# A change to a kernel

A Trainium2 kernel in Tile. Each change is traced through the code before it is run; then its result is given, and at the end why.

## The inputs

From the reference program:

~~~python
D_MODEL = 2048
BATCH = 1
SEQ = 256
DEPTH = 2
HEAD_DIM = 128
HA = 8
GA = 2
RA = HA // GA
HB = 8
WIN = 128
BLK = 128
GRID_W = 64
NA_KH = 8
NA_KW = 16
ROT_DIM = HEAD_DIM // 4
ROPE_THETA = 500000.0
D_FF = 5632
CONV_W = 3
EPS = 1e-6
NEG_INF = -1e30
QA_W = HA * HEAD_DIM
KA_W = GA * HEAD_DIM
QB_W = HB * HEAD_DIM
IN_SIZES = (QA_W, KA_W, KA_W, QB_W, QB_W, QB_W, D_MODEL, D_MODEL)
IN_COLS = QA_W + 2 * KA_W + 3 * QB_W + 2 * D_MODEL
kernel_name = "hybrid_window_gqa_neighbourhood_convffn_adaln"
_drawn_inputs = setup_inputs
def setup_inputs(seed: int = 0) -> dict:
    key = jax.random.key(seed)
    ks = jax.random.split(key, 22)
    def nrm(k, shape, scale):
        return jax.random.normal(k, shape, jnp.float32) * scale
    L, D = DEPTH, D_MODEL
    return {
        "x": nrm(ks[0], (BATCH, SEQ, D), 1.0),
        "c": nrm(ks[1], (BATCH, D), 1.0),
        "ada_w": nrm(ks[2], (L, D, 6 * D), 0.5 * D ** -0.5),
        "ada_b": nrm(ks[3], (L, 6 * D), 0.02),
        "norm_mix": 1.0 + nrm(ks[4], (L, D), 0.05),
        "norm_ffn": 1.0 + nrm(ks[5], (L, D), 0.05),
        "w_in": nrm(ks[6], (L, D, IN_COLS), D ** -0.5),
        "qn_a": 1.0 + nrm(ks[7], (L, HEAD_DIM), 0.05),
        "kn_a": 1.0 + nrm(ks[8], (L, HEAD_DIM), 0.05),
        "qn_b": 1.0 + nrm(ks[9], (L, HEAD_DIM), 0.05),
        "kn_b": 1.0 + nrm(ks[10], (L, HEAD_DIM), 0.05),
        "sink_a": nrm(ks[11], (L, HA), 1.0),
        "rel_bias_b": nrm(ks[12], (L, HB, 2 * NA_KH - 1, 2 * NA_KW - 1), 0.5),
        "w_proj_a": nrm(ks[13], (L, QA_W, D), QA_W ** -0.5),
        "w_proj_b": nrm(ks[14], (L, QB_W, D), QB_W ** -0.5),
        "w_out": nrm(ks[15], (L, D, D), D ** -0.5),
        "w_up": nrm(ks[16], (L, D, 2 * D_FF), D ** -0.5),
        "conv_w": nrm(ks[17], (L, CONV_W, 2 * D_FF), CONV_W ** -0.5),
        "conv_b": nrm(ks[18], (L, 2 * D_FF), 0.02),
        "w_down": nrm(ks[19], (L, D_FF, D), D_FF ** -0.5),
    }
def setup_inputs(seed=0):
    import zlib
    import numpy as np
    out = dict(_drawn_inputs(seed))
    spreads = {}
    factors = {'norm_mix': 8.0,
     'qn_a': 8.0,
     'kn_a': 8.0,
     'qn_b': 8.0,
     'kn_b': 8.0,
     'sink_a': 8.0,
     'conv_b': 7.016}
    for name, (base, spread) in spreads.items():
        noise = np.random.default_rng([zlib.crc32(name.encode()), seed]).standard_normal(out[name].shape)
        drawn = base * np.exp(spread * noise) if base else spread * noise
        out[name] = __import__('jax').numpy.asarray(drawn.astype(out[name].dtype))
    for name, factor in factors.items():
        out[name] = (out[name] * factor).astype(out[name].dtype)
    return out
~~~

## The kernel

This version passes the check below. Parts that the changes do not touch are left out, as marked.

~~~python
from collections import deque
from contextlib import ExitStack, nullcontext
import concourse.bass as bass
import concourse.tile as tile
from concourse import mybir
from concourse._compat import with_exitstack
from concourse.masks import make_identity
F32 = mybir.dt.float32
F32R = mybir.dt.float32r
AF = mybir.ActivationFunctionType
ALU = mybir.AluOpType
AX = mybir.AxisListType
P = 128
L = 2
D = 2048
S = 256
KC = D // P
HEAD = 128
HA, GA, HB = 8, 2, 8
ROT = HEAD // 4
HALF = ROT // 2
FF = 5632
FC = FF // P
EPS = 1e-6
# ... lines 25 to 38 stand in the diff
        parts.append(([range(a, e) for a, e in zip(at, ends)], range(gat, gend)))
        at, gat = ends, gend
    return parts
FIRST_TURN = 3
OUT_TURNS = [range(0, FIRST_TURN)] + [[mo] for mo in range(FIRST_TURN, KC)]
ADA_PLAN_0 = [(38, 32), (58, 48), (76, 66), (84, 70), (98, 80), (108, 80), (231, 143)]
ADA_PLAN_1 = [(8, 143), (76, 166), (84, 168), (99, 176), (108, 176), (128, 184), (142, 192)]
FIRST_RATE = [1.1, 0.85, 0.7]
ENDING = 15
WARM_IN = [8, 12, 6]
OWN = {2: "o", 3: "o", 4: "b1"}
AHEAD = 2
LATE = 3
BARE = [8, 12]
# ... lines 53 to 58 stand in the diff
ADA_ORDER = [i for part in ADA_ORDER for i in part]
def block_stream(l):
    seq = []
    bare = BARE[0] if l else 0
    if l:
        for kc in range(KC):
            seq += [("w_in", kc, GATE_A // P + mo) for mo in range(SIDE)]
        for mo in range(SIDE, bare):
            seq += [("w_in", kc, GATE_A // P + mo) for kc in range(KC)]
    for parts, gates in k_parts(l):
        for g, part in zip(QKV_GROUPS, parts):
            for kc in part:
                seq += [("w_in", kc, g // P + j) for j in range(4)]
        for mo in range(bare, KC):
            seq += [("w_in", kc, GATE_A // P + mo) for kc in gates]
    for mo in range(KC):
        seq += [("w_proj_a", kc, mo) for kc in range(HA)]
    for mo in range(KC):
        seq += [("w_in", kc, GATE_B // P + mo) for kc in range(KC)]
    for mo in range(KC):
        seq += [("w_proj_b", kc, mo) for kc in range(HB)]
    for mos in OUT_TURNS:
        seq += [("w_out", kc, mo) for kc in range(KC) for mo in mos]
    for gi, chunks in enumerate(FF_GROUPS):
        cols = [c + h * FC for c in chunks for h in range(2)]
        if gi == 0:
            for kc in range(KC):
                seq += [("w_up", kc, m) for m in cols[:SIDE]]
            cols = cols[SIDE:]
        for m in cols:
            seq += [("w_up", kc, m) for kc in range(KC)]
        for mos in OUT_TURNS:
            seq += [("w_down", kc, mo) for kc in chunks for mo in mos]
    return seq
OFF, ROW = 48, 64
STREAMS = [block_stream(l) for l in range(L)]
UB = 16
NU = len(STREAMS[0]) // UB
NA = len(ADA_ORDER)
@with_exitstack
def encoder(ctx: ExitStack, tc: tile.TileContext, a: dict, out: bass.AP):
    nc = tc.nc
    pool = lambda name, bufs, **kw: ctx.enter_context(tc.tile_pool(name=name, bufs=bufs, **kw))
    skips = []
    def skip(n, p=None):
        skips.append((p or pool(f"skip{len(skips)}", 1)).tile([P, n // 4], F32, name=f"skip{len(skips)}"))
        nc.vector.memset(skips[-1][:], 0.0)
    const = pool("const", 1)
    lay = pool("lay", 2)
    rawp = pool("raw", 4)
# ... lines 109 to 115 stand in the diff
    ident = const.tile([P, P], F32, name="ident")
    make_identity(nc, ident[:])
    mean = const.tile([P, 1], F32, name="mean")
    nc.vector.memset(mean[:], 1.0 / D)
    mhalf = const.tile([P, 8], F32, name="mhalf")
    nc.vector.memset(mhalf[:], -0.5)
    eps = const.tile([P, 1], F32, name="eps")
    nc.vector.memset(eps[:], EPS)
    def load(src, shape, name, p=const, **kw):
        t = p.tile(shape, F32, name=name, **kw)
        nc.sync.dma_start(t[:], src)
        return t
    cact = const.tile([P, D], F32, name="cact")
    nc.sync.dma_start(cact[:1], a["c"])
    one = sm.tile([1, P], F32, name="one", tag="one", bufs=1)
    nc.vector.memset(one[:], 1.0)
    for i in range(0, D, 512):
        cb = ax.tile([P, 512], F32, name="cb", tag="ax")
        nc.tensor.matmul(cb[:], one[:], cact[:1, i : i + 512], start=True, stop=True)
        nc.scalar.activation(out=cact[:, i : i + 512], in_=cb[:], func=AF.Silu)
    x = const.tile([P, KC, S], F32, name="x")
    skip(64, const)
    skip(224)
    sp = pool("s", 1)
    def place(tag, n, dt, name):
        return sp.tile([P, n, S], dt, name=name, tag=tag)
    def chunks_of(p, tag, room, name, n=None):
        n = n or room
        t = p.tile([P, room * 2 * S], F32R, name=name, tag=tag)
        at = [2 * S * k + (ROW - OFF if k == n - 1 < room - 1 else 0) for k in range(n)]
        return [t[:, i : i + 2 * S].rearrange("p (a s) -> p a s", a=2) for i in at]
    def led(name):
        t = hp.tile([P, KC * 2 * S + OFF], F32R, name=name, tag="h")
        at = [0] + [OFF + 2 * S * k for k in range(1, KC)]
        return [t[:, i : i + 2 * S].rearrange("p (a s) -> p a s", a=2) for i in at]
    def paired(dt, name):
        t = ev.tile([P, 2 * S + ROW], dt, name=name, tag="u", bufs=2)
        return t[:, ROW - OFF : ROW - OFF + 2 * S].rearrange("p (a s) -> p a s", a=2)
    mods, amods, nrms, done = {}, {}, {}, {0: 0, 1: 0}
    own = {}
    def ada(l):
        mod = lay.tile([P, 96], F32, name=f"mod{l}", tag="mod")
        ab = load(a["ab"][l], [P, 96], f"ab{l}", lay, tag="ab")
        nrm = load(a["nrm"][l], [P, 2, KC], f"nrm{l}", lay, tag="nrm")
        amod = lay.tile([P, 2, KC], F32, name=f"amod{l}", tag="amod")
        mods[l], amods[l] = mod, amod
        for n, i in enumerate(ADA_ORDER):
            if l == 0 and n in OWN:
# ... lines 164 to 167 left out
                raw = t[:, KC // 2 * k : KC // 2 * (k + 1)].rearrange("p k s -> p (k s)")
            else:
                raw = rawp.tile([P, D], F32, name=f"aw{l}_{n}", tag="raw")
# ... lines 171 to 175 left out
            part, kc = divmod(i, KC)
# ... lines 177 to 184 left out
    class Paced:
# ... lines 186 to 189 left out
        def add(self, gen, rate, late=0.0):
# ... lines 191 to 214 left out
    def unit(l, u):
        raw = rawp.tile([P, UB * P], F32, name=f"w{l}_{u}", tag="raw")
# ... lines 217 to 219 left out
        at = OFF if streamed else 0
# ... lines 221 to 229 left out
    def feature_block(ps, hl, j, act, first, last):
        hi, lo = hl[:, 0, j * P : (j + 1) * P], hl[:, 1, j * P : (j + 1) * P]
        out = ps[:, : act[0].shape[-1]]
        nc.tensor.matmul(out, hi, act[0], start=first, stop=False)
        nc.tensor.matmul(ps[:, :S], hi, act[1], start=False, stop=False)
        nc.tensor.matmul(out, lo, act[0], start=False, stop=last)
    class Stream:
        def __init__(self, l):
            self.l, self.u, self.at = l, 0, UB
            self.halves = None
            self.ahead = deque()
        def prefetch(self, n):
            for _ in range(n):
# ... lines 243 to 246 left out
        def next_block(self):
            if self.at == UB:
# ... lines 249 to 252 left out
                self.u, self.at = self.u + 1, 0
            j = self.at
            self.at += 1
            return self.halves[j // 8], j % 8
        def features(self, acts, evacs, late=None, at={}):
            pss = [mm.tile([P, 512], F32, name=f"ps{self.l}_{self.u}_{self.at}_{m}", tag="mm") for m in range(len(evacs))]
            for i, act in enumerate(acts):
                if late and i == len(acts) - LATE:
                    late()
                if i in at:
                    at[i]()
                for ps in pss:
                    hl, j = self.next_block()
                    feature_block(ps, hl, j, (act[:, 0], act[:, 1]) if not isinstance(act, tuple) else act, i == 0, i == len(acts) - 1)
                    if self.at == UB:
# ... lines 268 to 270 left out
        def tokens(self, h, kcs):
            pss = [mm.tile([P, 512], F32, name=f"ps{self.l}_{self.u}_t{t}", tag="mm") for t in range(2)]
            for kc in kcs:
                for _ in range(4):
                    hl, j = self.next_block()
                j -= 3
                hi, lo = hl[:, 0, j * P : (j + 4) * P], hl[:, 1, j * P : (j + 4) * P]
                for t, ps in enumerate(pss):
                    xh, xl = (h[kc][:, i, t * P : (t + 1) * P] for i in range(2))
                    nc.tensor.matmul(ps[:], xh, hi, start=kc == kcs[0], stop=False)
                    nc.tensor.matmul(ps[:], xh, lo, start=False, stop=False)
                    nc.tensor.matmul(ps[:], xl, hi, start=False, stop=kc == kcs[-1])
# ... lines 283 to 291 stand in the diff
            for _ in range(n):
                tc.keep_in_program_order(nc.tensor.matmul(ps[:, :P], ident[:], ident[:], start=True, stop=True))
    class Squares:
        def __init__(self, name):
# ... lines 296 to 302 stand in the diff
            if mo == KC - 1:
                self.last = sq
        def total(self, i, src):
            for t in range(2):
                tc.keep_in_program_order(
                    nc.tensor.matmul(self.ps[:, i, t : t + 1], src[:, t * P : (t + 1) * P], mean[:], start=True, stop=True)
                )
        def first(self):
            self.total(0, self.acc)
            self.head = sm.tile([P, 2], F32, name="nsa", tag="nsa")
            nc.vector.tensor_scalar(out=self.head[:], in0=self.ps[:, 0], scalar1=EPS, scalar2=None, op0=ALU.add)
    def rsqrt(dst, src, n, k):
        nc.vector.tensor_scalar(out=src, in0=src, scalar1=1.0 / n, scalar2=EPS, op0=ALU.mult, op1=ALU.add)
        nc.gpsimd.tensor_tensor(out=dst, in0=src, in1=mhalf[:, :k], op=ALU.pow)
    def spread(rs, warmth=0):
        rb = ax.tile([P, 512], F32, name="rb", tag="ax")
        for t in range(2):
            tc.keep_in_program_order(
                nc.tensor.transpose(rb[:, t * P : (t + 1) * P], rs[:, t : t + 1].broadcast_to([P, P]), ident[:])
            )
        warm(warmth)
        rbs = ev.tile([P, S], F32, name="rbs", tag="sqa", bufs=1)
        nc.scalar.copy(rbs[:], rb[:, :S])
        return rbs
    def roots(ss):
# ... lines 328 to 349 stand in the diff
            if w:
                n, homes = 4, ["a", "b0", "b1", "y0", "y1", "y2"]
            else:
                n, homes = 5, ["a", "b0", "b1"]
            self.half = 320 if w else 288
            self.chunks = []
            for tag in homes + ["qn"]:
                size, k = {"a": (12, n), "b": (12, n), "y": (4, 1), "q": (4, 1)}[tag[0]]
                home, kw = (at, {"bufs": 1}) if tag == "qn" else (sp, {})
                t = home.tile([P, size * S], F32R, name=f"bare{l}_{w}_{tag}", tag=tag, **kw)
                for i in range(k):
                    off = 2 * self.half * i + (0 if self.chunks else ROW - OFF)
                    c = t[:, off : off + 2 * self.half].rearrange("p (a s) -> p a s", a=2)
                    self.chunks.append((c[:, 0, : S + 2], c[:, 1, :S]))
            assert len(self.chunks) == KC
        def add(self, kc):
            need(self.l, 48 * self.w + 2 * kc + 2)
# ... lines 367 to 376 stand in the diff
            self.sums.total(1, self.sums.last)
            ss = sm.tile([P, 2], F32, name="nss", tag="nss")
            nc.vector.tensor_tensor(out=ss[:], in0=self.sums.head[:], in1=self.sums.ps[:, 1], op=ALU.add)
            self.rs = roots(ss)
        def roots(self):
            self.rbs = spread(self.rs)
            self.h = led(f"h{self.l}_{self.w}")
            self.steps = normed(self.l, self.w, self.h, self.rbs)
# ... lines 385 to 395 stand in the diff
        n = heads * HEAD
        ss = sm.tile([P, 8], F32, name="qss", tag="qss")
        for t, ps in enumerate(pss):
            sq = at.tile([P, 512], F32, name="qsq", tag="qsq", bufs=1)
            nc.scalar.activation(out=sq[:, :n], in_=ps[:, cols : cols + n], func=AF.Square)
            nc.vector.tensor_reduce(
                out=ss[:, t * heads : (t + 1) * heads], in_=sq[:, :n].rearrange("p (h d) -> p h d", d=HEAD), axis=AX.X, op=ALU.add
            )
        rs = sm.tile([P, 8], F32, name="qrs", tag="qrs")
        rsqrt(rs[:, : 2 * heads], ss[:, : 2 * heads], HEAD, 2 * heads)
        def norm():
            qn = at.tile([P, 2, 4, HEAD], F32, name="qn", tag="qn", bufs=1)
            for t, ps in enumerate(pss):
                nc.vector.tensor_tensor(
                    out=qn[:, t, :heads],
                    in0=ps[:, cols : cols + n].rearrange("p (h d) -> p h d", d=HEAD),
                    in1=rs[:, t * heads : (t + 1) * heads].unsqueeze(2).broadcast_to([P, heads, HEAD]),
                    op=ALU.mult,
                )
            if rot is not None:
                x1, x2 = qn[:, :, :heads, :HALF], qn[:, :, :heads, HALF:ROT]
                tab = [rot[:, i].unsqueeze(2).broadcast_to([P, 2, heads, HALF]) for i in range(4)]
                tm = []
                for i in range(2):
                    z = ev.tile([P, S], F32, name=f"rt{i}", tag="z")
                    z = z[:].rearrange("p (i t h d) -> p i t h d", i=2, t=2, h=4)
                    tm += [z[:, 0, :, :heads], z[:, 1, :, :heads]]
                for i, src in enumerate((x1, x2, x2, x1)):
                    nc.vector.tensor_tensor(out=tm[i], in0=src, in1=tab[i], op=ALU.mult)
                nc.vector.tensor_tensor(out=x1, in0=tm[0], in1=tm[1], op=ALU.subtract)
                nc.vector.tensor_tensor(out=x2, in0=tm[2], in1=tm[3], op=ALU.add)
            bg.defer(lambda: turn(qn))
        def turn(qn):
            for t in range(2):
                ps = ax.tile([P, 4, P], F32, name="qtp", tag="ax")
                for h in range(heads):
                    nc.tensor.transpose(ps[:, h], qn[:, t, h], ident[:])
                nc.scalar.activation(
                    out=dst[:, :, t * P : (t + 1) * P], in_=ps[:, :heads], func=AF.Identity, scale=gain
# ... lines 435 to 437 left out
    def attend(qT, kT, v, mask, scale, sink, o):
        sc = ax.tile([P, 2, S], F32, name="sc", tag="ax")
        for t in range(2):
            nc.tensor.matmul(sc[:, t], qT[:, t * P : (t + 1) * P], kT, start=True, stop=True)
        p = at.tile([P, 2, S], F32, name="p", tag="p")
        m = sm.tile([P, 2], F32, name="m", tag="m")
        for t in range(2):
            nc.vector.tensor_tensor_reduce(
                out=p[:, t], in0=sc[:, t], in1=mask[:, t], scale=scale, scalar=-3.0e38 if sink is None else sink,
                op0=ALU.add, op1=ALU.max, accum_out=m[:, t : t + 1],
            )
        nm = sm.tile([P, 2], F32, name="nm", tag="nm")
        nc.vector.tensor_scalar(out=nm[:], in0=m[:], scalar1=-1.0, scalar2=None, op0=ALU.mult)
        den = sm.tile([P, 2], F32, name="den", tag="den")
        for t in range(2):
            nc.scalar.activation(out=p[:, t], in_=p[:, t], func=AF.Exp, bias=nm[:, t : t + 1], accum_out=den[:, t : t + 1])
        if sink is not None:
            es = sm.tile([P, 2], F32, name="es", tag="es")
            nc.scalar.activation(out=es[:], in_=nm[:], func=AF.Exp, bias=sink)
            nc.vector.tensor_tensor(out=den[:], in0=den[:], in1=es[:], op=ALU.add)
        ri = sm.tile([P, 2], F32, name="ri", tag="ri")
        nc.vector.reciprocal(out=ri[:], in_=den[:])
# ... lines 460 to 465 stand in the diff
                nc.tensor.transpose(tp[:, k, t * P : (t + 1) * P], p[:, t, k * P : (k + 1) * P], ident[:])
        pT = at.tile([P, 2, S], F32, name="pT", tag="pT", bufs=1)
        nc.scalar.copy(pT[:], tp[:])
        yield
# ... lines 470 to 475 stand in the diff
    def urgent(yes):
        return tc.high_priority() if yes else nullcontext()
    def drain(gen):
        for _ in gen:
            pass
    gens = {0: ada(0), 1: ada(1)}
    def ada_all():
        yield from gens[0]
        yield from gens[1]
    adas = ada_all()
    def plan(l, u):
        corners = (ADA_PLAN_0, ADA_PLAN_1)[l]
        for (u0, n0), (u1, n1) in zip(corners, corners[1:]):
            if u0 <= u <= u1:
                while sum(done.values()) < n0 + (n1 - n0) * (u - u0) // (u1 - u0):
                    next(adas)
# ... lines 492 to 504 stand in the diff
    mean_sq = sm.tile([P, 2], F32, name="ms_in", tag="nsa")
    with tc.high_priority():
        acc = place("y0", 4, F32, "sq_in")
        for i in range(0, KC, 4):
            sq = acc if i == 0 else place(f"y{1 + i // 4 % 2}", 4, F32, f"sq_in{i}")
            if i // 4 % 2:
                nc.vector.tensor_tensor(out=sq[:], in0=x[:, i : i + 4], in1=x[:, i : i + 4], op=ALU.mult)
            else:
                nc.scalar.activation(out=sq[:], in_=x[:, i : i + 4], func=AF.Square)
            if i:
                nc.vector.tensor_tensor(out=acc[:], in0=acc[:], in1=sq[:], op=ALU.add)
        for n in (2, 1):
            nc.vector.tensor_tensor(out=acc[:, :n], in0=acc[:, :n], in1=acc[:, n : 2 * n], op=ALU.add)
        warm(WARM_IN[0])
        ps = ax.tile([P, 2], F32, name="ss_in", tag="ss", bufs=1)
        for t in range(2):
            tc.keep_in_program_order(
                nc.tensor.matmul(ps[:, t : t + 1], acc[:, 0, t * P : (t + 1) * P], mean[:], start=True, stop=True)
            )
# ... lines 524 to 532 stand in the diff
        sink = load(a["sink"][l], [P, HA], f"sink{l}", lay, tag="sink")
        cw = load(a["cw"][l], [P, 2 * FC, 4], f"cw{l}", lay, tag="cw", bufs=1)
        nc.vector.tensor_scalar(out=gains[:, 2:3], in0=gains[:, 2:3], scalar1=SCALE, scalar2=None, op0=ALU.mult)
        rots = []
        for w in range(2):
            rot = lay.tile([P, 4, 2, HALF], F32, name=f"rot{l}_{w}", tag=f"rot{w}")
            for i, (f, g) in enumerate(((0, 0), (1, 1), (0, 1), (1, 0))):
                nc.vector.tensor_tensor(
                    out=rot[:, i], in0=cs[:, f],
                    in1=rg[:, w, g * HALF : (g + 1) * HALF].unsqueeze(1).broadcast_to([P, 2, HALF]), op=ALU.mult,
                )
            rots.append(rot)
        return gains, sink, cw, rots
    for l in range(L):
        st = Stream(l) if l == 0 else nxt
        mod = mods.get(l)
# ... lines 549 to 558 stand in the diff
        ya = place("o", 16, F32, f"ya{l}")
# ... lines 560 to 567 stand in the diff
                st.features(bare.chunks, [bare_gate(mo)])
            bg.finish(bare.steps)
            h = bare.h
        packs = [place("a", 12, F32, f"packA{l}"), place("b0", 12, F32, f"packB{l}_0"), place("b1", 12, F32, f"packB{l}_1")]
        kTa, qTa = packs[0][:, 0:3:2], packs[0][:, 4:12]
        def va(k, g):
            return packs[0][:, 2 * k + 1, g * HEAD : (g + 1) * HEAD]
        ready, heads = [0], [0]
        oA, oB = [], []
        def head_a(i):
            g = i // (HA // GA)
            if i >= 6:
                oA.append(paired(F32R, f"oA{l}_{i}"))
            elif i % 2 == 0:
                o = place(("y0", "y1", "y2")[i // 2], 4, F32R, f"oA{l}_{i}")
                oA.extend((o[:, :2], o[:, 2:]))
            yield
            yield from attend(
                qTa[:, i], kTa[:, g], lambda k: va(k, g), tables[0], SCALE, sink[:, i : i + 1], lambda: oA[i],
            )
# ... lines 588 to 599 stand in the diff
                o = place("a", 12, F32R, f"oB{l}_{hb}")
                oB.extend(o[:, 2 * i : 2 * i + 2] for i in range(6))
            elif hb == 6:
                oB.extend(chunks_of(sp, "b0", 6, f"oB{l}_{hb}", 2))
            return oB[hb]
        def attention():
            todo = [(3, head_a, i) for i in range(HA)] + [(6 + 3 * (i // 4), head_b, i) for i in range(HB)]
            live = []
            while todo or live:
                for head in list(live):
                    if next(head, bg) is bg:
                        live.remove(head)
                        heads[0] += 1
                if todo and ready[0] >= todo[0][0]:
                    live.append(todo[0][1](todo[0][2]))
                    next(live[-1])
                    todo.pop(0)
                yield
        job = attention()
        def attended(n):
            while heads[0] < n:
                next(job)
# ... lines 622 to 628 stand in the diff
            if l == 0:
                bg.pace(job0, FIRST_RATE[pi])
            for g, part in enumerate(groups):
                have_h(part)
                pss = st.tokens(h, part)
                if pi == max(0, len(parts) - 2) and g == 0:
                    gains, sink, cw, rots = small(l)
                dst = packs[g // 3][:, 4 * (g % 3) : 4 * (g % 3) + 4]
                rows = dst.rearrange("p (t a) s -> p t (a s)", t=2)
                if not last or pi > 0:
                    for t, ps in enumerate(pss):
                        if pi == 0:
                            nc.scalar.copy(rows[:, t], ps[:])
                        else:
                            nc.vector.tensor_tensor(out=rows[:, t], in0=ps[:], in1=rows[:, t], op=ALU.add)
                    pss = [rows[:, t] for t in range(2)]
# ... lines 645 to 648 left out
                vcol = {0: GA * HEAD, 4: 0, 7: 0}.get(g)
                if vcol is not None and pi == 0:
                    for t in range(2):
                        nc.scalar.copy(rows[:, t, vcol:], pss[t][:, vcol:])
                if g == 0:
                    qk_rows(pss, GA, rots[1], gains[:, 1:2], kTa, have)
                elif g < 3:
                    qk_rows(pss, 4, rots[0], gains[:, 0:1], dst, have)
                elif vcol is None:
                    qk_rows(pss, 4, None, gains[:, 3:4] if g in (3, 6) else gains[:, 2:3], dst, have)
                else:
                    have()
                if g == 2:
                    bg.add(job, ATT[l])
            have_h(gates)
            for mo in range(BARE[0] if l else 0, KC):
                def gate_a(ps):
                    src = ps
                    if pi > 0:
# ... lines 668 to 681 stand in the diff
        for tag in ("y0", "y1", "y2"):
            t = place(tag, 4, F32, f"gb{l}_{tag}")
            gb += [t[:, i] for i in range(4)]
        for i in range(2):
            t = paired(F32, f"gb{l}_{i}")
# ... lines 687 to 693 stand in the diff
        bg.finish(job)
        merged = led(f"merged{l}")
# ... lines 696 to 704 stand in the diff
            nc.vector.scalar_tensor_tensor(out=x[:, mo], in0=ps, scalar=gt, in1=x[:, mo], op0=ALU.mult, op1=ALU.add)
        sums = Squares(f"ssm{l}")
        bare = Bare(l, 1, sums)
        need(l, 48)
        ms = merged
        def out_evac(mo):
            def evac(ps):
                residual(ps, mo, 2)
                sums.add(mo)
                bare.add(mo)
            return evac
        for mos in OUT_TURNS:
            end = mos[0] == KC - 1
# ... lines 718 to 721 left out
        def conv(ps, ch, u):
            w = cw[:, ch]
            nc.scalar.activation(out=u, in_=ps, func=AF.Identity, scale=w[:, 1:2], bias=w[:, 3:4])
            for j, to, of in ((0, slice(1, S), slice(0, S - 1)), (2, slice(0, S - 1), slice(1, S))):
                nc.vector.scalar_tensor_tensor(
                    out=u[:, to], in0=ps[:, of], scalar=w[:, j : j + 1], in1=u[:, to], op0=ALU.mult, op1=ALU.add
                )
        for gi, chunks in enumerate(FF_GROUPS):
            acts = []
            homes = [(tag, n) for tag, n in (("a", 12), ("b0", 12), ("b1", 12))] if gi % 2 else [("o", 16), ("y0", 4), ("y1", 4), ("y2", 4)]
            def act_of(c):
                while len(acts) <= c - chunks[0]:
                    tag, n = homes.pop(0)
                    acts.extend(chunks_of(sp, tag, n // 2, f"act{l}_{gi}_{tag}", min(n // 2, len(chunks) - len(acts))))
                return acts[c - chunks[0]]
            sil = {}
            def level(ps):
                if ps.shape[-1] == S:
                    return ps
                z, sh = bare.level(ps)
                nc.scalar.activation(out=z[:], in_=z[:], func=AF.Identity, bias=sh[:, :1])
                return z[:]
            def g_evac(ps, c):
                u = sil[c] = paired(F32, "u")
                conv(level(ps), c, u[:, 0])
                nc.scalar.activation(out=u[:, 0], in_=u[:, 0], func=AF.Silu)
            def v_evac(ps, c):
                u = sil.pop(c)
                conv(level(ps), FC + c, u[:, 1])
                nc.vector.tensor_tensor(out=u[:, 1], in0=u[:, 1], in1=u[:, 0], op=ALU.mult)
# ... lines 752 to 755 left out
            for cs in sets:
                fns = [lambda p, e=e, c=c: e(p, c) for c in cs for e in (g_evac, v_evac)]
                src = bare.chunks if gi == 0 and cs[0] < BARE[1] // 2 else bare.h
# ... lines 759 to 791 left out
        if l < L - 1:
            bare = over
def kernel(**inputs):
# ... lines 795 to 800 left out
    for l in range(L):
        views = {m: inp[m][l].reshape(inp[m].shape[1] // P, P, -1, P) for m in mats}
        flat = ws[l]
        for i, (m, kc, mo) in enumerate(block_stream(l)):
# ... lines 805 to 808 left out
    one = np.ones((L, ROT), np.float32)
# ... lines 810 to 819 left out
    cs = np.stack([np.cos(ang), np.sin(ang)], 0).astype(np.float32).reshape(2, 2, P, HALF).transpose(2, 0, 1, 3)
    i = np.arange(S)
    maskA = np.where(np.abs(i[:, None] - i[None, :]) <= 128, 0.0, NEG).astype(np.float32)
    maskA = maskA.reshape(2, P, S).transpose(1, 0, 2)
    rows, col = i // GRID_W, i % GRID_W
# ... lines 825 to 828 left out
    bias = inp["rel_bias_b"][:, :, dr, dc]
    bias[:, :, ~seen] = np.float32(NEG)
    bias = bias.reshape(L, HB, 2, P, S).transpose(0, 1, 3, 2, 4)
# ... lines 832 to 855 left out
~~~

## The check

Each version is built for the chip and then run in the instruction-level simulator with its race detector on. The run must end, and the outputs must be finite and agree with the reference within bounds. A version can fail by a data race, a semaphore race, a deadlock, NaN or inf, wrong values, a read of memory that it has not written, or a refusal by the build. The simulator fills memory that was never written with NaN and refuses most reads of bytes that still belong to an earlier tile. Tile gives a tile its slot at its first write; tiles of one tag take their slots in the order in which the code first writes them, while other ready work may be reordered; a deadlock over slots is found when the kernel is built. The race detector takes semaphore waits and drains, with what follows from them, as order. Queue order serves between TensorE's matmuls and transposes, except in the row-tile case below; on another engine it does not order a compute instruction's write after an earlier compute instruction's read, whatever the distance. It also counts as data races, when nothing orders them, two engines on one PSUM bank and 32-partition quadrant, reads included; two matmuls from different row tiles of one tiling mode into one bank and quadrant; and two Pool instructions in which different Q7 cores both read or both write the same 16 partitions, the cores being counted from each operand's start partition. A wait on an engine's compute instruction covers its earlier compute instructions. Most reads of SBUF or PSUM bytes last written under another tensor's name are refused, padding included.

## Change 1, to the kernel above

~~~diff
--- before.py
+++ after.py
@@ -25,14 +25,23 @@
 NEG = -1e30
 SCALE = HEAD ** -0.5
 GRID_W, NA_KH, NA_KW = 64, 8, 16
+ROWS, BAND = S // GRID_W, NA_KW // 2
+BANDS = GRID_W // BAND
+EDGE = ROWS * BAND
+NEAR = P + EDGE
 QKV_GROUPS = [1024, 0, 512, 2560, 3584, 1536, 3072, 4096, 2048]
 GATE_A, GATE_B = 4608, 6656
 FF_SIZES = [14, 17, 13]
 FF_GROUPS = [list(range(sum(FF_SIZES[:i]), sum(FF_SIZES[: i + 1]))) for i in range(3)]
-K_ENDS = [
-    [([2, 2, 2, 3, 3, 4, 4, 4, 4], 6), ([8, 8, 9, 10, 10, 11, 10, 10, 12], 13), ([KC] * 9, KC)],
-    [([KC] * 9, KC)],
-]
+K_ENDS = [[([2, 2, 2, 3, 3, 4, 4, 4, 4], 6), ([8, 8, 9, 10, 10, 11, 10, 10, 12], 13), ([KC] * 9, KC)], [([KC] * 9, KC)]]
+def natural(z, own=True):
+    if own:
+        return z.rearrange("p (r b c) -> p r b c", r=ROWS, c=BAND)
+    return z.rearrange("p (b r c) -> p r b c", r=ROWS, c=BAND)
+def banded(z, own=True):
+    if own:
+        return z.rearrange("p (b r c) -> p b r c", r=ROWS, c=BAND)
+    return z.rearrange("p (r b c) -> p b r c", r=ROWS, c=BAND)
 def k_parts(l):
     parts, at, gat = [], [0] * len(QKV_GROUPS), 0
     for ends, gend in K_ENDS[l]:
@@ -53,6 +62,13 @@
 SIDE = 4
 SQUARES_AT, ROOTS_AT = 2, 6
 H_RATE = [2.7, 1.7]
+TANH = 0
+LAG = 1
+BIAS_ACT = 0
+XR = 2
+GAP = 0
+PB = 2
+RB = 3
 ATT = [1.288, 0.4]
 ATT_B = [0.21, 0.21]
 ADA_ORDER = [[p * KC + k for k in range(KC) for p in ps] for ps in ((0, 1), (2,), (3, 4), (5,))]
@@ -109,7 +125,7 @@
     hlp = pool("hl", 4)
     hp = pool("h", 1)
     ev = pool("ev", 3)
-    at = pool("at", 2)
+    at = pool("at", PB)
     sm = pool("sm", 3)
     mm = pool("mm", 4, space=bass.MemoryType.PSUM)
     ax = pool("ax", 3, space=bass.MemoryType.PSUM)
@@ -283,9 +299,25 @@
                 if self.at == UB:
                     self.tick()
             return pss
-    def split(dst, src):
-        nc.scalar.copy(dst[:, 0], src)
-        nc.vector.tensor_tensor(out=dst[:, 1], in0=src, in1=dst[:, 0].bitcast(F32), op=ALU.subtract)
+    def split(dst, src, scale=None):
+        if scale is None:
+            nc.scalar.copy(dst[:, 0], src)
+            nc.vector.tensor_tensor(out=dst[:, 1], in0=src, in1=dst[:, 0].bitcast(F32), op=ALU.subtract)
+            return
+        nc.scalar.activation(out=dst[:, 0], in_=src, func=AF.Identity, scale=scale)
+        nc.vector.scalar_tensor_tensor(
+            out=dst[:, 1], in0=src, scalar=scale, in1=dst[:, 0].bitcast(F32), op0=ALU.mult, op1=ALU.subtract
+        )
+    def half_tanh(dst, src, **kw):
+        if not TANH:
+            nc.scalar.activation(out=dst, in_=src, func=AF.Sigmoid, **kw)
+            return
+        nc.scalar.activation(out=dst, in_=src, func=AF.Tanh, scale=0.5, **kw)
+    def gated(dst, half, src):
+        if not TANH:
+            nc.vector.tensor_tensor(out=dst, in0=src, in1=half, op=ALU.mult)
+            return
+        nc.vector.scalar_tensor_tensor(out=dst, in0=half, scalar=1.0, in1=src, op0=ALU.add, op1=ALU.mult)
     def warm(n):
         if n:
             ps = ax.tile([P, 512], F32, name="warm", tag="ax")
@@ -296,7 +328,7 @@
             self.acc = ev.tile([P, S], F32, name="sqa", tag="sqa", bufs=1)
             self.ps = ax.tile([P, 2, 2], F32, name=name, tag="ss", bufs=1)
         def add(self, mo):
-            sq = self.acc if mo == 0 else ev.tile([P, S], F32, name="sq", tag="r")
+            sq = self.acc if mo == 0 else ev.tile([P, S], F32, name="sq", tag="r", bufs=RB)
             nc.scalar.activation(out=sq[:], in_=x[:, mo], func=AF.Square)
             if 0 < mo < KC - 1:
                 nc.vector.tensor_tensor(out=self.acc[:], in0=self.acc[:], in1=sq[:], op=ALU.add)
@@ -328,22 +360,40 @@
         rs = sm.tile([P, 2], F32, name="nrs", tag="nrs")
         nc.gpsimd.tensor_tensor(out=rs[:], in0=ss[:], in1=mhalf[:, :2], op=ALU.pow)
         return rs
-    def normed(l, w, h, rbs):
+    def normed(l, w, h, rbs, xrs=None):
         mod, amod = mods[l], amods[l]
         for kc in range(KC):
             t = ev.tile([P, S], F32, name="ht", tag="z")
             sh = mod[:, 3 * w * KC + kc : 3 * w * KC + kc + 1]
-            nc.vector.scalar_tensor_tensor(
-                out=t[:], in0=x[:, kc], scalar=amod[:, w, kc : kc + 1], in1=rbs[:], op0=ALU.mult, op1=ALU.mult
-            )
-            nc.scalar.activation(out=h[kc][:, 0], in_=t[:], func=AF.Identity, bias=sh)
-            nc.vector.scalar_tensor_tensor(
-                out=h[kc][:, 1], in0=t[:], scalar=sh, in1=h[kc][:, 0].bitcast(F32), op0=ALU.add, op1=ALU.subtract
-            )
+            gain = amod[:, w, kc : kc + 1]
+            if w == 0:
+                if xrs:
+                    src = xrs[kc]
+                else:
+                    src = t[:]
+                    nc.vector.tensor_tensor(out=banded(t[:]), in0=banded(x[:, kc], False), in1=banded(rbs[:], False), op=ALU.mult)
+                nc.scalar.activation(out=t[:], in_=src, func=AF.Identity, scale=gain, bias=sh)
+                split(h[kc], t[:])
+            else:
+                nc.vector.scalar_tensor_tensor(out=t[:], in0=x[:, kc], scalar=gain, in1=rbs[:], op0=ALU.mult, op1=ALU.mult)
+                nc.scalar.activation(out=h[kc][:, 0], in_=t[:], func=AF.Identity, bias=sh)
+                nc.vector.scalar_tensor_tensor(
+                    out=h[kc][:, 1], in0=t[:], scalar=sh, in1=h[kc][:, 0].bitcast(F32), op0=ALU.add, op1=ALU.subtract
+                )
             yield
     def first_h(h):
         rbs = spread(roots(mean_sq), WARM_IN[2])
-        yield from normed(0, 0, h, rbs)
+        homes = [place(tag, 4, F32, f"xr_{tag}") for tag in ("y0", "y1", "y2")] + [at.tile([P, 4, S], F32, name="xr_qn", tag="qn", bufs=1)]
+        xrs = [homes[kc // 4][:, kc % 4] for kc in range(KC)]
+        steps = normed(0, 0, h, rbs, xrs)
+        for kc in range(KC):
+            for k in range(XR) if kc == 0 else [kc + XR - 1]:
+                if k < KC:
+                    nc.vector.tensor_tensor(
+                        out=banded(xrs[k]), in0=banded(x[:, k], False), in1=banded(rbs[:], False), op=ALU.mult
+                    )
+            next(steps)
+            yield
     class Bare:
         def __init__(self, l, w, sums):
             self.l, self.w, self.sums = l, w, sums
@@ -367,10 +417,16 @@
             c, scale = self.chunks[kc], amods[self.l][:, self.w, kc : kc + 1]
             sh = mods[self.l][:, 3 * self.w * KC + kc : 3 * self.w * KC + kc + 1]
             hi, lo = c
-            nc.scalar.activation(out=hi[:, :S], in_=x[:, kc], func=AF.Identity, scale=scale)
-            nc.vector.scalar_tensor_tensor(
-                out=lo, in0=x[:, kc], scalar=scale, in1=hi[:, :S].bitcast(F32), op0=ALU.mult, op1=ALU.subtract
-            )
+            if self.w:
+                nc.scalar.activation(out=hi[:, :S], in_=x[:, kc], func=AF.Identity, scale=scale)
+                nc.vector.scalar_tensor_tensor(
+                    out=lo, in0=x[:, kc], scalar=scale, in1=hi[:, :S].bitcast(F32), op0=ALU.mult, op1=ALU.subtract
+                )
+            else:
+                z = ev.tile([P, S], F32, name="xs", tag="z")
+                nc.scalar.activation(out=banded(z[:]), in_=banded(x[:, kc], False), func=AF.Identity, scale=scale)
+                nc.scalar.copy(hi[:, :S], z[:])
+                nc.vector.tensor_tensor(out=lo, in0=z[:], in1=hi[:, :S].bitcast(F32), op=ALU.subtract)
             nc.scalar.copy(hi[:, S : S + 1], sh)
             nc.vector.tensor_tensor(out=hi[:, S + 1 :], in0=sh, in1=hi[:, S : S + 1].bitcast(F32), op=ALU.subtract)
         def squares(self):
@@ -385,11 +441,16 @@
             bg.add(self.steps, H_RATE[self.w])
         def at(self):
             return {SQUARES_AT: self.squares, ROOTS_AT: self.roots}
-        def level(self, ps):
+        def level(self, ps, scale=1.0):
             z = ev.tile([P, S], F32, name="lev", tag="z")
             sh = sm.tile([P, 3], F32, name="lsh", tag="lsh")
-            nc.scalar.activation(out=sh[:, 1:], in_=ps[:, S : S + 2], func=AF.Copy, accum_out=sh[:, :1])
-            nc.vector.tensor_tensor(out=z[:], in0=ps[:, :S], in1=self.rbs[:], op=ALU.mult)
+            nc.scalar.activation(out=sh[:, 1:], in_=ps[:, S : S + 2], func=AF.Copy, scale=scale, accum_out=sh[:, :1])
+            if self.w:
+                nc.vector.tensor_tensor(out=z[:], in0=ps[:, :S], in1=self.rbs[:], op=ALU.mult)
+            else:
+                nc.vector.tensor_tensor(
+                    out=banded(z[:]), in0=banded(ps[:, :S]), in1=banded(self.rbs[:], False), op=ALU.mult
+                )
             return z, sh
     def qk_rows(pss, heads, rot, gain, dst, then):
         cols = 0
@@ -460,6 +521,8 @@
         for t in range(2):
             nc.scalar.activation(out=p[:, t], in_=p[:, t], func=AF.Copy, scale=ri[:, t : t + 1])
         yield
+        for _ in range(GAP):
+            yield
         tp = ax.tile([P, 2, S], F32, name="tp", tag="ax")
         for k in range(2):
             for t in range(2):
@@ -470,6 +533,53 @@
         po = ax.tile([P, 512], F32, name="po", tag="ax")
         for k in range(2):
             nc.tensor.matmul(po[:, :S], v(k), pT[:, k], start=k == 0, stop=k == 1)
+        o = o()
+        nc.scalar.copy(o[:, 0], po[:, :S])
+        nc.vector.tensor_tensor(out=o[:, 1], in0=po[:, :S], in1=o[:, 0].bitcast(F32), op=ALU.subtract)
+    def attend_near(qT, kT, v, mask, o):
+        at_k = [0, S - NEAR]
+        sc = ax.tile([P, 2, S], F32, name="sc", tag="ax")
+        for t in range(2):
+            nc.tensor.matmul(
+                sc[:, t, :NEAR], qT[:, t * P : (t + 1) * P], kT[:, at_k[t] : at_k[t] + NEAR], start=True, stop=True
+            )
+        flat = at.tile([P, 2 * NEAR + P - EDGE], F32, name="p", tag="p")
+        nc.gpsimd.memset(flat[:, NEAR : P + NEAR - EDGE], 0.0)
+        p = [flat[:, t * (P + NEAR - EDGE) :][:, :NEAR] for t in range(2)]
+        m = sm.tile([P, 2], F32, name="m", tag="m")
+        for t in range(2):
+            nc.vector.tensor_tensor_reduce(
+                out=p[t], in0=sc[:, t, :NEAR], in1=mask[:, t], scale=1.0, scalar=-3.0e38,
+                op0=ALU.add, op1=ALU.max, accum_out=m[:, t : t + 1],
+            )
+        nm = sm.tile([P, 2], F32, name="nm", tag="nm")
+        nc.vector.tensor_scalar(out=nm[:], in0=m[:], scalar1=-1.0, scalar2=None, op0=ALU.mult)
+        den = sm.tile([P, 2], F32, name="den", tag="den")
+        for t in range(2):
+            nc.scalar.activation(
+                out=p[t], in_=p[t], func=AF.Exp, bias=nm[:, t : t + 1], accum_out=den[:, t : t + 1]
+            )
+        ri = sm.tile([P, 2], F32, name="ri", tag="ri")
+        nc.vector.reciprocal(out=ri[:], in_=den[:])
+        for t in range(2):
+            nc.scalar.activation(out=p[t], in_=p[t], func=AF.Copy, scale=ri[:, t : t + 1])
+        yield
+        for _ in range(GAP):
+            yield
+        tp = ax.tile([P, 512], F32, name="tp", tag="ax")
+        for i, k in enumerate((P, 0, NEAR + P, NEAR)):
+            nc.tensor.transpose(tp[:, i * P : (i + 1) * P], flat[:, k : k + P], ident[:])
+        pT = at.tile([P, 2, S], F32, name="pT", tag="pT", bufs=1)
+        pT = pT[:].rearrange("p a s -> p (a s)")
+        nc.scalar.copy(pT[:, : 3 * P], tp[:, P // 2 : P // 2 + 3 * P])
+        yield
+        po = ax.tile([P, 512], F32, name="po", tag="ax")
+        for t in range(2):
+            own, edge = P // 2 + t * P, t * 5 * P // 2
+            nc.tensor.matmul(po[:, t * P : (t + 1) * P], v(t), pT[:, own : own + P], start=True, stop=False)
+            nc.tensor.matmul(
+                po[:, (t + 1) * P // 2 : (t + 2) * P // 2], v(1 - t), pT[:, edge : edge + P // 2], start=False, stop=True
+            )
         o = o()
         nc.scalar.copy(o[:, 0], po[:, :S])
         nc.vector.tensor_tensor(out=o[:, 1], in0=po[:, :S], in1=o[:, 0].bitcast(F32), op=ALU.subtract)
@@ -492,13 +602,17 @@
     def need(l, n):
         while done[l] < n:
             next(adas)
+    hs_done = [0]
     def ada_and_h(steps):
         for kc in range(KC):
             while done[0] < 2 * kc + 1:
                 next(adas)
                 yield
             next(adas)
+            if LAG:
+                yield
             next(steps)
+            hs_done[0] = kc + 1
             yield
     for i in range(0, KC, 4):
         nc.sync.dma_start(x[:, i : i + 4], a["xT"][:, i : i + 4])
@@ -524,9 +638,23 @@
         warm(WARM_IN[1])
         nc.scalar.activation(out=mean_sq[:], in_=ps[:], func=AF.Identity, bias=eps[:])
     tables = []
+    PERM_BIAS = lambda o, i: nc.scalar.copy(o, i) if BIAS_ACT else nc.gpsimd.tensor_copy(o, i)
+    def by_bands(to, src):
+        for b in range(BANDS):
+            half, i = divmod(b * EDGE, P)
+            for h in range(2):
+                rows = src[h].rearrange("(r q) n -> r q n", r=ROWS // 2)[:, b * BAND : (b + 1) * BAND]
+                nc.sync.dma_start(to(half)[i + h * EDGE // 2 : i + (h + 1) * EDGE // 2], rows)
     def small(l):
         if l == 0:
-            tables.extend((load(a["maskA"], [P, 2, S], "maskA"), load(a["cs"], [P, 2, 2, HALF], "cs")))
+            mask, cs = const.tile([P, 2, S], F32, name="maskA"), const.tile([P, 2, 2, HALF], F32, name="cs")
+            raw = at.tile([P, 2, S], F32, name="mask_in", tag="p")
+            by_bands(lambda t: raw[:, t], a["maskA"].rearrange("p h s -> h p s"))
+            for f in range(2):
+                by_bands(lambda t: cs[:, f, t], a["cs"].rearrange("p f h d -> f h p d")[f])
+            for t in range(2):
+                nc.scalar.copy(banded(mask[:, t]), banded(raw[:, t], False))
+            tables.extend((mask, cs))
         cs = tables[1]
         gains = load(a["gains"][l], [P, 4], f"gains{l}", lay, tag="gains")
         rg = load(a["rg"][l], [P, 2, ROT], f"rg{l}", lay, tag="rg")
@@ -549,10 +677,10 @@
         if l == 0:
             h = led("h0_0")
             job0 = ada_and_h(first_h(h))
-            while done[0] < 2:
+            while hs_done[0] < 1:
                 next(job0)
             st.prefetch(1)
-            while done[0] < 2 * K_ENDS[0][0][0][0]:
+            while hs_done[0] < K_ENDS[0][0][0][0]:
                 next(job0)
             mod = mods[0]
             bg.add(job0, FIRST_RATE[0])
@@ -560,8 +688,8 @@
         if l:
             def bare_gate(mo):
                 def evac(ps):
-                    z, sh = bare.level(ps)
-                    nc.scalar.activation(out=ya[:, mo], in_=z[:], func=AF.Sigmoid, bias=sh[:, :1])
+                    z, sh = bare.level(ps, 0.5 if TANH else 1.0)
+                    half_tanh(ya[:, mo], z[:], bias=sh[:, :1])
                 return evac
             st.features(bare.chunks, [bare_gate(mo) for mo in range(SIDE)], at=bare.at())
             for mo in range(SIDE, BARE[0]):
@@ -588,12 +716,16 @@
         def head_b(hb):
             b, i = packs[1 + hb // 4], hb % 4
             v = b[:, 4:8].rearrange("p (t a) s -> p t (a s)", t=2)
-            bias = at.tile([P, 2, S], F32, name="bias", tag="bias", bufs=1)
-            nc.sync.dma_start(bias[:], a["bias"][l, hb])
+            raw = at.tile([P, 2, S], F32, name="bias_in", tag="biasr", bufs=1)
+            by_bands(lambda t: raw[:, t], a["bias"][l, hb].rearrange("p h k -> h p k"))
+            bias = at.tile([P, 2, NEAR], F32, name="bias", tag="bias", bufs=1)
+            for t in range(2):
+                PERM_BIAS(
+                    bias[:, t].rearrange("p (b r c) -> p b r c", r=ROWS, c=BAND), banded(raw[:, t], False)[:, t * (BANDS - 5) : t * (BANDS - 5) + 5]
+                )
             yield
-            yield from attend(
-                b[:, 8 + i], b[:, i], lambda k: v[:, k, i * HEAD : (i + 1) * HEAD], bias, 1.0, None,
-                lambda: oB_of(hb),
+            yield from attend_near(
+                b[:, 8 + i], b[:, i], lambda k: v[:, k, i * HEAD : (i + 1) * HEAD], bias, lambda: oB_of(hb),
             )
         def oB_of(hb):
             if hb == 0:
@@ -622,7 +754,7 @@
         hs = h
         parts = k_parts(l)
         def have_h(part):
-            while l == 0 and done[0] < 2 * part.stop:
+            while l == 0 and hs_done[0] < part.stop:
                 next(job0)
         for pi, (groups, gates) in enumerate(parts):
             last = pi == len(parts) - 1
@@ -668,14 +800,14 @@
                         nc.vector.tensor_tensor(out=ya[:, mo], in0=ps, in1=ya[:, mo], op=ALU.add)
                         src = ya[:, mo]
                     if last:
-                        nc.scalar.activation(out=ya[:, mo], in_=src, func=AF.Sigmoid)
+                        half_tanh(ya[:, mo], src)
                     elif pi == 0:
                         nc.scalar.copy(ya[:, mo], ps)
                 st.features([hs[k] for k in gates], [gate_a])
         attended(HA)
         for mo in range(KC):
             def proj_a(ps):
-                nc.vector.tensor_tensor(out=ya[:, mo], in0=ps, in1=ya[:, mo], op=ALU.mult)
+                gated(ya[:, mo], ya[:, mo], ps)
             st.features(oA, [proj_a])
         bg.pace(job, ATT_B[l])
         gb = []
@@ -687,7 +819,7 @@
             gb += [t[:, 0], t[:, 1]]
         def gate_b(mo):
             def evac(ps):
-                nc.scalar.activation(out=gb[mo], in_=ps, func=AF.Sigmoid)
+                half_tanh(gb[mo], ps)
             return evac
         for mo in range(KC):
             st.features(hs, [gate_b(mo)])
@@ -696,9 +828,11 @@
         for mo in range(KC):
             def merge(ps):
                 z = ev.tile([P, S], F32, name="m", tag="z")
-                nc.vector.tensor_tensor(out=z[:], in0=ps, in1=gb[mo], op=ALU.mult)
+                gated(z[:], gb[mo], ps)
                 nc.vector.tensor_tensor(out=z[:], in0=z[:], in1=ya[:, mo], op=ALU.add)
-                split(merged[mo], z[:])
+                hi, lo = (natural(merged[mo][:, i]) for i in range(2))
+                nc.scalar.copy(hi, natural(z[:], False))
+                nc.vector.tensor_tensor(out=lo, in0=natural(z[:], False), in1=hi.bitcast(F32), op=ALU.subtract)
             st.features(oB, [merge])
         def residual(ps, mo, part):
             gt = mod[:, part * KC + mo : part * KC + mo + 1]
~~~

### Trace

1. Hunks in order.
- Constants: ROWS=256//64=4, BAND=8, BANDS=8, EDGE=32, NEAR=160; views `natural`, `banded`.
- Knobs: TANH=0, LAG=1, BIAS_ACT=0, XR=2, GAP=0, PB=2, RB=3; `at` keeps bufs 2, tag "r" keeps 3.
- `split` gains an unused scale; `half_tanh` and `gated` reduce to the old Sigmoid and mult; `level` scale is 1.0.
- `normed` w=0 and `first_h`: h in banded token order; xr tiles in tags y0,y1,y2,qn.
- `Bare.add`, `level` for w=0: banded, extra "z" tile.
- `attend_near`: new; tags ax, p, pT.
- `ada_and_h`, `have_h`: counter `hs_done`.
- `by_bands`, `small`: permuted mask and cs, raw in tag "p".
- `head_b`: new tag "biasr", bias [P,2,160], Pool copy.
- `merge`: back to natural order.

2. Permutation. Banded index = 32b+8r+c, natural = 64r+8b+c. `banded(z)` and `banded(x, False)` both give [p,b,r,c], so out is banded and x, rbs are natural. In `level`, w=0, ps is banded and `self.rbs` natural, as the views say. ya, gb, oA, oB are all banded; `merge` writes `natural(merged)` from `natural(z, False)`, both [p,r,b,c], so w_out sees natural order and x stays natural. Consistent throughout.

3. `by_bands`. src[h] has 128 rows, r=2, q=64: grid row 2h+r, columns 8b..8b+7. b=0: half 0, i=0, partitions 0:16 (h=0), 16:32 (h=1). b=3: i=96, partitions 96:112, 112:128. b=7: half 1, i=96. Partition i+16h+8r+c = i+8·row+c matches the banded index. All 128 partitions of both halves are written. The DMA pairs a [16,n] destination with a [2,8,n] source, equal element counts; the Trainium skill does not say whether the builder takes unequal ranks. For cs, `"p f h d -> f h p d"`[f] matches the host shape (P,2,2,HALF), and `cs[:, f, t]` is fully written. Mask columns are permuted by `banded(mask[:, t])`; attention A is order-free once the mask rows, columns and rope agree.

4. Does 160 keys cover the window? Query half 0 is columns 0..31; with a 16-wide window clipped to the grid, column 31 reaches 23..38, so columns 0..39, bands 0..4, suffice. Half 1, column 32 reaches 24..39, so bands 3..7, keys from 96 = `S - NEAR`. The bias slice `t*(BANDS-5)`: 0:5 and 3:8, matches. The lines forming `seen` are left out; the cover holds for NA_KW=16.

5. `flat` layout. Width 320+128-32=416. memset covers 160:256. p[0]=0:160, p[1]=256:416. Transposes, blocks in tp:
- i=0, k=128: flat 128:256, rows 0..31 = q-half 0 on keys 128..159, rest zero.
- i=1, k=0: q-half 0 on keys 0..127.
- i=2, k=288: 288:416, p[1] offsets 32..159 = keys 128..255.
- i=3, k=160: 160:288, rows 0..95 zero, rows 96..127 = keys 96..127.
Every byte read was written under this tile.

6. Copy `pT[:, :384] <- tp[:, 64:448]`: pT 0:64 = block 0 queries 64..127; 64:192 = block 1; 192:320 = block 2; 320:384 = block 3 queries 0..63. t=0: own=64, v(0), out po 0:128; edge=0, out 64:128, v(1). t=1: own=192, v(1), out 128:256; edge=320, out 128:192, v(0). Are the dropped queries safe? Queries 0..63 are columns 0..15, reaching at most column 22, never band 4 (32..39). Half 1 queries 64..127 are columns 48..63, reaching down to 40, never band 3. Their weights are exp(-1e30)=0, so nothing is lost.

7. Written-bits in po. The Trainium skill, "PSUM — Partial Sum Buffer", states that a first matmul clears the bits of the whole bank but not data. Order: t=0 start, t=0 accumulate on 64:128 (bits set), t=1 start (clears; data 0:128 stays), t=1 accumulate on 128:192. Could t=1's start move before t=0's accumulate? The two have no byte overlap, but both wait on the same pT copy and po slot, with v long ready, and lie in one bank of one tile; likely program priority puts t=0 first. All matmuls use K=128, no row tiles. The sums survive.

8. Pool instructions. memset on flat, `gpsimd.tensor_copy` of bias, and the pow ops all start at partition 0 with 128 partitions, so each Q7 core keeps its own 16. No PSUM operand. The copy's patterns have three free dims. The memset is ordered against the prior "p" tile by slot release and against the transposes by RAW.

9. `first_h` slots. Trips: kc=0 writes xr 0,1; kc=1 writes xr 2; kc=14 writes xr 15; kc=15 none. Each xr k precedes `next(steps)` for k. xr_y0 follows sq_in, whose readers precede mean_sq. xr_qn is first written at kc=11 (k=12). Is a "qn" tile written earlier and still live, or created while xr_qn lives? `qk_rows` stands after lines 645 to 648, left out; values need the full K, so it belongs to the last part, where `have_h(part)` with stop=16 now forces hs_done=16 and all xr reads are traced. oA in y0..y2 comes later still. xr_qn is 4·256·4=4096 B, the size of qn [2,4,128].

10. `hs_done`. With LAG a yield lies between ada and h, so the old `done` test would run early; every wait now uses `hs_done`. `K_ENDS[0][0][0][0]` is the list [2,2,...]? K_ENDS[0][0] is the tuple, [0] the list, [0] the integer 2. Good. `have_h(gates)` uses range.stop. Calls to `need`/`plan` only advance adas further; `next(adas)` then runs into later items, as in the old code.

11. Tag "z", bufs 3. `normed` w=0 holds one t, in place on ACT. `Bare.add` w=0 holds one z, read at once. No cycle forms.

12. Tag "p", bufs 2. mask_in is read by two ACT copies straight after; released before any head. Heads hold p over one yield as before. "biasr" bufs 1: raw is written and copied before the yield. "bias" bufs 1: the next head's bias write follows, in `attention`, the live heads' steps, so the earlier head's reduce is already traced.

13. SBUF growth: biasr +2048 B, bias 2048→1280 B, net +1280 B per partition. The total cannot be formed from the printed pools; the kernel reuses tags tightly, so a space refusal remains possible. PSUM: tp [P,512] is one bank in tag ax, unchanged count.

14. Operand legality. F32R outputs through 4-D views on ACT and DVE in `merge`; `hi.bitcast(F32)` on a view of equal width. `level` takes one PSUM input. Copy with float scale 1.0 is an immediate. `split(h[kc], t[:])` is the old two-op form. Precision: hi+lo still carry t.

15. Weighing. No index, permutation or slot fault follows from the printed lines. The riskiest new access is the two-group po sequence, closed by the order of `start=True` then `start=False` within each t of `for t in range(2)`. Remaining possibilities are a build refusal over the 1280 B or the DMA rank mismatch. The forecast is a pass.

Verdict before the run: it passes the check (chance of passing: 66 in 100).

### Result

The version passed the check.

## Why change 1 passed

A near version failed with a data race:

~~~text
PsumBankConflict: PSUM bank conflict (core 0): PE WRITE(tp_3099) and the earlier PE WRITE(tp_3099) both use PSUM bank 6, partitions 0-31, and nothing orders them: the earlier instruction is PE instruction #1828 and engine PE is only synchronized with PE instructions through #1778. PSUM collision: two Tensor Engine matmuls from different row tiles (stationary operands at SBUF partitions 64 and 0, tiling mode 64x128) write the same PSUM bank quadrant (partitions 0-127 and 0-127) without ordering. The PE array runs different row tiles of one tiling mode concurrently; on trn2 this is NRT error 1004 (PSUM_COLLISION) at 4 or more fp32 columns per matmul and silently wrong sums at 1-2 columns.
[cut]
~~~

From that version to this one:

~~~diff
--- before.py
+++ after.py
@@ -544,10 +544,11 @@
                 sc[:, t, :NEAR], qT[:, t * P : (t + 1) * P], kT[:, at_k[t] : at_k[t] + NEAR], start=True, stop=True
             )
-        p = at.tile([P, 2 * NEAR], F32, name="p", tag="p")
-        flat, p = p, p[:].rearrange("p (t n) -> p t n", t=2)
+        flat = at.tile([P, 2 * NEAR + P - EDGE], F32, name="p", tag="p")
+        nc.gpsimd.memset(flat[:, NEAR : P + NEAR - EDGE], 0.0)
+        p = [flat[:, t * (P + NEAR - EDGE) :][:, :NEAR] for t in range(2)]
         m = sm.tile([P, 2], F32, name="m", tag="m")
         for t in range(2):
             nc.vector.tensor_tensor_reduce(
-                out=p[:, t], in0=sc[:, t, :NEAR], in1=mask[:, t], scale=1.0, scalar=-3.0e38,
+                out=p[t], in0=sc[:, t, :NEAR], in1=mask[:, t], scale=1.0, scalar=-3.0e38,
                 op0=ALU.add, op1=ALU.max, accum_out=m[:, t : t + 1],
             )
@@ -557,34 +558,26 @@
         for t in range(2):
             nc.scalar.activation(
-                out=p[:, t, :NEAR], in_=p[:, t, :NEAR], func=AF.Exp, bias=nm[:, t : t + 1], accum_out=den[:, t : t + 1]
+                out=p[t], in_=p[t], func=AF.Exp, bias=nm[:, t : t + 1], accum_out=den[:, t : t + 1]
             )
         ri = sm.tile([P, 2], F32, name="ri", tag="ri")
         nc.vector.reciprocal(out=ri[:], in_=den[:])
         for t in range(2):
-            nc.scalar.activation(out=p[:, t, :NEAR], in_=p[:, t, :NEAR], func=AF.Copy, scale=ri[:, t : t + 1])
+            nc.scalar.activation(out=p[t], in_=p[t], func=AF.Copy, scale=ri[:, t : t + 1])
         yield
         for _ in range(GAP):
             yield
         tp = ax.tile([P, 512], F32, name="tp", tag="ax")
-        near = [slice(P // 2, P), slice(0, P // 2)]
-        for t in range(2):
-            nc.tensor.transpose(tp[:, t * P : (t + 1) * P], p[:, t, t * EDGE : t * EDGE + P], ident[:])
-        for t in range(2):
-            k = P if t == 0 else NEAR + EDGE - P
-            nc.tensor.transpose(
-                tp[:, 2 * P + t * P // 2 : 2 * P + (t + 1) * P // 2], flat[near[t], k : k + P], ident[near[t], near[t]]
-            )
+        for i, k in enumerate((P, 0, NEAR + P, NEAR)):
+            nc.tensor.transpose(tp[:, i * P : (i + 1) * P], flat[:, k : k + P], ident[:])
         pT = at.tile([P, 2, S], F32, name="pT", tag="pT", bufs=1)
         pT = pT[:].rearrange("p a s -> p (a s)")
-        nc.scalar.copy(pT[:, : 3 * P], tp[:, : 3 * P])
+        nc.scalar.copy(pT[:, : 3 * P], tp[:, P // 2 : P // 2 + 3 * P])
         yield
         po = ax.tile([P, 512], F32, name="po", tag="ax")
         for t in range(2):
-            nc.tensor.matmul(po[:, t * P : (t + 1) * P], v(t), pT[:, t * P : (t + 1) * P], start=True, stop=False)
-        for t in range(2):
-            keys = slice(0, EDGE) if t == 0 else slice(P - EDGE, P)
+            own, edge = P // 2 + t * P, t * 5 * P // 2
+            nc.tensor.matmul(po[:, t * P : (t + 1) * P], v(t), pT[:, own : own + P], start=True, stop=False)
             nc.tensor.matmul(
-                po[:, (t + 1) * P // 2 : (t + 2) * P // 2], v(1 - t)[keys], pT[keys, 2 * P + t * P // 2 : 2 * P + (t + 1) * P // 2],
-                start=False, stop=True,
+                po[:, (t + 1) * P // 2 : (t + 2) * P // 2], v(1 - t), pT[:, edge : edge + P // 2], start=False, stop=True
             )
         o = o()
~~~

The weakest place is `tp` in `attend_near`, where four transposes write one PSUM bank. The rule is stated in the message, and the Trainium skill page "PSUM — Partial Sum Buffer" agrees: TensorE queue order does not separate matmuls from different row tiles of one tiling mode that write one bank and quadrant.

The near version transposed `flat[near[t], k : k + P]` with `near = [slice(P // 2, P), slice(0, P // 2)]`. These are the stationary operands at partitions 64 and 0, mode 64x128, that the message names on `tp_3099`. Each writes 64 columns, above the 4 at which the message gives error 1004.

This version uses `nc.tensor.transpose(tp[:, i * P : (i + 1) * P], flat[:, k : k + P], ident[:])`. Every operand spans 128 partitions, so no row tile arises.

`nc.gpsimd.memset(flat[:, NEAR : P + NEAR - EDGE], 0.0)` zeroes columns 160:256. The edge blocks 128:256 and 160:288 therefore hold 32 keys and 96 zeros each, which lets the edge matmul take all of `v(1 - t)`.

The near version's `v(1 - t)[keys]`, at partitions 0 and 96 into `po`, was likely a second such pair (not run). Its two `start=True` matmuls, both ahead of the edge sums, would clear the first group's written-bits (not run). This version has neither.

On a chip. No chip run of this version is shown, and a pass in the simulator leaves that open.

The trace in hindsight. Steps 5 to 7 decided it; their offsets recount correctly. "All matmuls use K=128, no row tiles" is the closing fact, though step 7 applied it to `po`, and step 15 did not name `tp`, where the near version failed.

Step 11's "in place on ACT" is false for layer 0, where `src = xrs[kc]`; it holds only without `xrs`.

Steps 4 and 6 rested on the left-out lines forming `seen`, and step 9 on left-out lines before the `qk_rows` calls. Step 7's "program priority puts t=0 first" was a guess.

The pass settles the 1280 B growth and the unequal DMA ranks for the build, and the `po` order for this build in the simulator.

To carry over. When a change narrows transposes or matmuls to part of a tile, check the start partition of each operand: slices at different row tiles of one tiling mode must not write one PSUM bank and quadrant on queue order alone. Where zero padding keeps the operands at 128 partitions instead, check that the padding is written and that each `start=True` follows the previous group's last sum in that bank.
